# A change to a kernel

A Trainium2 kernel in Tile. Each change is traced through the code before it is run; then its result is given, and at the end why.

## The inputs

From the reference program:

~~~python
D_MODEL = 1024
BATCH = 1
SEQ = 256
DEPTH = 2
HEAD_DIM = 64
EPS = 1e-6
S5_WIDTH = 256
S5_GROUP = 16
S5_GROUPS = S5_WIDTH // S5_GROUP
S5_STATE = 64
CONV_WIDTH = D_MODEL - S5_WIDTH
CONV_HEADS = CONV_WIDTH // HEAD_DIM
CONV_K = 3
IN_EVEN = S5_WIDTH + 3 * CONV_WIDTH
MOBA_HEADS = 4
NSA_HEADS = 12
NSA_KV_HEADS = 2
NSA_GROUP = NSA_HEADS // NSA_KV_HEADS
MOBA_W = MOBA_HEADS * HEAD_DIM
NSA_W = NSA_HEADS * HEAD_DIM
KV_W = NSA_KV_HEADS * HEAD_DIM
IN_ODD = 3 * MOBA_W + NSA_W + 6 * KV_W + 3 * NSA_HEADS
MOBA_BLOCK = 256
MOBA_TOPK = 3
CMP_BLOCK = 32
CMP_STRIDE = 16
CMP_HIDDEN = 256
SEL_BLOCK = 64
SEL_TOPK = 8
WINDOW = 512
Q_BLOCK = 64
FORCED_SCORE = 1e4
N_GROUPS = 4
EXPERTS_PER_GROUP = 4
N_EXPERTS = N_GROUPS * EXPERTS_PER_GROUP
EXPERT_TOPK = 2
EXPERT_FF = 256
kernel_name = 'hybrid_s5_conv_moba_nsa_hmoe'
~~~

The reference program's inputs, by name, type and shape:

~~~text
x: float32 [1, 256, 1024]
ev_norm_mix: float32 [1, 1024]
ev_w_in: float32 [1, 1024, 2560]
ev_w_out: float32 [1, 1024, 1024]
s5_lam_re: float32 [1, 16, 64]
s5_lam_im: float32 [1, 16, 64]
s5_log_dt: float32 [1, 16]
s5_b_re: float32 [1, 16, 64, 16]
s5_b_im: float32 [1, 16, 64, 16]
s5_c_re: float32 [1, 16, 16, 64]
s5_c_im: float32 [1, 16, 16, 64]
s5_d: float32 [1, 256]
s5_w_glu: float32 [1, 256, 256]
conv_w: float32 [1, 3, 768]
conv_b: float32 [1, 768]
od_norm_mix: float32 [1, 1024]
od_w_in: float32 [1, 1024, 2340]
od_w_out: float32 [1, 1024, 1024]
moba_q_norm: float32 [1, 64]
moba_k_norm: float32 [1, 64]
nsa_q_norm: float32 [1, 64]
nsa_kcmp_norm: float32 [1, 64]
nsa_ksel_norm: float32 [1, 64]
nsa_kwin_norm: float32 [1, 64]
cmp_pe_k: float32 [1, 32, 64]
cmp_w1_k: float32 [1, 2048, 256]
cmp_w2_k: float32 [1, 256, 64]
cmp_pe_v: float32 [1, 32, 64]
cmp_w1_v: float32 [1, 2048, 256]
cmp_w2_v: float32 [1, 256, 64]
moe_norm: float32 [2, 1024]
moe_w_group: float32 [2, 1024, 4]
moe_b_group: float32 [2, 4]
moe_w_expert: float32 [2, 1024, 16]
moe_b_expert: float32 [2, 16]
moe_w_gate: float32 [2, 16, 1024, 256]
moe_w_up: float32 [2, 16, 1024, 256]
moe_w_down: float32 [2, 16, 256, 1024]
~~~

## The kernel

This version passes the check below. Parts that the changes do not touch are left out, as marked.

~~~python
import math
from contextlib import ExitStack
import concourse.bass as bass
import concourse.tile as tile
from concourse import mybir
from concourse._compat import with_exitstack
F32 = mybir.dt.float32
F32R = mybir.dt.float32r
BF = mybir.dt.bfloat16
I32 = mybir.dt.int32
AF = mybir.ActivationFunctionType
OP = mybir.AluOpType
AX = mybir.AxisListType
EPS = 1e-6
RND = 12582912.0
LOG2E = 1.4426950408889634
LN2H, LN2L = 0.693359375, -2.12194440e-4
EXPC = (1 / 720, 1 / 120, 1 / 24, 1 / 6, 0.5, 1.0, 1.0)
NEG = -1e30
P = 128
_CST = {}
_SML = {}
_S5 = {}
def _table(d, items):
    o = 0
    for n, w in items:
        d[n] = (o, w)
        o += w
    return o
NCST = _table(_CST, [("tri", 128), ("iota", 64), ("cmask", 128), ("m01", 32), ("blk", 128), ("rep", 192), ("bm", 6), ("first", 16)])
NSM0 = 8 * 3 + 12 + 32 + 128
NSML = _table(_SML, [("ldt", 8), ("lr", 8), ("li", 8), ("trig", 12), ("gcol", 32), ("ident", 128),
                     ("d", 2), ("cw", 18), ("cb", 6), ("gain", 6),
                     ("rb", 40), ("wr", 320), ("pe", 32), ("w2", 256)])
NS5 = _table(_S5, [("b", 256), ("c", 256), ("glu", 512)])
KN = dict(w0=10, w1=6, w2=9, w3=4, ord='T0 S3 C1 M3 E2 Q V-1 D', lo="v" * 14 + "ppvvpppvv" + "p" * 13, y1=3, y3=3, y4=2, y5=3, y7=2, y6=1, yc1=1, yc2=2, yc3=1, qh=9, qa=4, q0=2, ahead=3, dp=(1, 3, 5, 7, 9, 11, 13))
OD_SLABS = [(0, 512), (512, 292), (804, 512), (1316, 512), (1828, 512)]
@with_exitstack
def tile_trunk(ctx: ExitStack, tc: tile.TileContext, x, cst, sml, s5c, ev_w_in, ev_w_out, od_w_in, od_w_out,
               cw1k, cw1v, w_gate, w_up, w_down, out, stop=9):
    nc = tc.nc
    pe, ve, ac, po, sy = nc.tensor, nc.vector, nc.scalar, nc.gpsimd, nc.sync
    cpool = ctx.enter_context(tc.tile_pool(name="consts", bufs=1))
    ring = ctx.enter_context(tc.tile_pool(name="ring", bufs=10))
    big = ctx.enter_context(tc.tile_pool(name="big", bufs=1))
    psum = ctx.enter_context(tc.tile_pool(name="psum", bufs=2, space=bass.MemoryType.PSUM))
    def ps(tag, shape, dt=F32):
        return psum.tile(shape, dt, name=tag, tag=tag, bufs={"acc": 3, "mm": 2, "tp": 2, "o": 1}[tag])
    ctx.enter_context(tc.manual_schedule())
    h = big.tile([P, 2, 1024], F32, name="h")
    S = cpool.tile([P, NSML], F32, name="sml")
    C = cpool.tile([P, NCST], F32, name="cst")
    sy.dma_start(S[:, :NSM0], sml[:, :NSM0])
    for t in range(2):
        sy.dma_start(h[:, t], x[t * P:(t + 1) * P, :])
    def cs(n):
        o, w = _CST[n]
        return C[:, o:o + w]
    def sm(n):
        o, w = _SML[n]
        return S[:, o:o + w]
    ident = sm("ident")
    zero = cpool.tile([P, P], BF, name="zero")
    ve.memset(zero, 0.0)
    spare = cpool.tile([P, 1], F32, name="spare")
    ve.memset(spare, 1.0)
    gcol = sm("gcol").rearrange("p (i c) -> p i c", i=4)
    def slab():
        return ring.tile([P, 2048], F32, name="slab")
    def load_ev(i, parts=1):
        out = []
        for k in range(2):
            s = slab().rearrange("p (i n) -> p i n", i=2)
            n = 2 // parts
            for m in range(parts):
                o = 4 * i + 2 * k + m * n
                sy.dma_start(s[:, m * n:(m + 1) * n], ev_w_in[o:o + n].rearrange("i p n -> p i n"))
            out += [s[:, m].rearrange("p (c n) -> p c n", c=8) for m in range(2)]
        return out
    def load_od(i):
        off, n = OD_SLABS[i]
        out = []
        for k in range(2):
            s = slab()[:, :4 * n]
            sy.dma_start(s, bass.AP(tensor=od_w_in.tensor, offset=od_w_in.offset + off * 1024 + k * 4 * n,
                                    ap=[[8 * n, P], [1, 4 * n]]))
            out.append(s.rearrange("p (c n) -> p c n", c=4))
        return out
    def load_out(src):
        out = []
        for k in range(4):
            s = slab().rearrange("p (c n) -> p c n", c=2)
            sy.dma_start(s, src[k * 2 * P:(k + 1) * 2 * P, :].rearrange("(c p) n -> p c n", p=P))
            out += [s[:, 0], s[:, 1]]
        return out
    def load_expert(l, e, s=None):
        out = []
        for m in range(2):
            v = (slab() if s is None else s[m]).rearrange("p (k c n) -> p k c n", k=2, c=4)
            for k, w in enumerate((w_gate, w_up)):
                sy.dma_start(v[:, k], w[l, e].rearrange("(p c) f -> p c f", c=8)[:, 4 * m:4 * m + 4])
            out.append(v)
        return out
    def load_down(l, e):
        out = []
        for k in range(2):
            s = slab().rearrange("p (c n) -> p c n", c=2)
            sy.dma_start(s, w_down[l, e + k].rearrange("(p c) d -> p c d", c=2))
            out.append(s)
        return out
    MAGIC = float(0x5F3759DF)
    half = [slice(0, 64), slice(64, 128)]
    def rsq2(pool, y, v, shape, eng=None):
        e = eng or ve
        t = [pool.tile(list(shape), F32, name=f"rsq{i}_{len(shape)}_{shape[-1]}", bufs=2) for i in range(2)]
# ... lines 116 to 125 left out
    def sumsq(ss, t):
        junk = big.tile([P, 1024], BF, name="junk")
        ac.activation(junk, h[:, t], AF.Square, accum_out=ss[:, t:t + 1])
    def rstd(ss, eng=None):
        if eng is ac:
            rs, e = big.tile([P, 2], F32, name="rs", bufs=2), [big.tile([P, 2], F32, name=f"rt{i}", bufs=2) for i in range(2)]
            ve.tensor_scalar(ss, ss, 1.0 / 1024, EPS, op0=OP.mult, op1=OP.add)
            ac.activation(e[0], ss, AF.Sqrt)
            ve.reciprocal(rs, e[0])
            ve.tensor_tensor(e[1], rs, rs, op=OP.mult)
            ve.scalar_tensor_tensor(e[1], e[1], -0.5, ss, op0=OP.mult, op1=OP.mult)
            ve.scalar_tensor_tensor(rs, e[1], 1.5, rs, op0=OP.add, op1=OP.mult)
            return rs
        rs = big.tile([P, 2], F32, name="rs", bufs=2)
        (eng or ve).tensor_scalar(ss, ss, 1.0 / 1024, EPS, op0=OP.mult, op1=OP.add)
        rsq2(big, rs, ss, (P, 2), eng)
        return rs
    def new_ss():
        return big.tile([P, 2], F32, name="ss", bufs=2)
    def split(hi, lo, src, eng=None):
        ac.activation(hi, src, AF.Copy)
        (eng or ve).tensor_tensor(lo, src, hi.bitcast(F32), op=OP.subtract)
    def copy(i, o, s):
        if i % 2:
            ac.activation(o, s, AF.Copy)
        else:
            ve.tensor_copy(o, s)
    def col(v, c):
        return v.rearrange("k (p c) -> k c p", c=8)[:, c]
    def h_T(i):
        xh = big.tile([P, 8, 256], F32R, name="xh")
        xl = big.tile([P, 8, 256], F32R, name="xl")
# ... lines 158 to 174 left out
    def warm(n):
        p = ps("tp", [P, 512])
        for _ in range(n):
            pe.matmul(p.rearrange("p (a n) -> p a n", a=4), zero, zero[:, None, :].to_broadcast([P, 4, P]), start=True,
                      stop=True)
    def late_consts():
        nonlocal identb, trib, cmaskb, onesb, wr
        identb = cpool.tile([P, P], BF, name="identb")
        po.tensor_copy(identb, ident)
        trib = cpool.tile([P, P], BF, name="trib")
        po.tensor_copy(trib, cs("tri"))
        cmaskb = cpool.tile([P, P], BF, name="cmaskb")
        po.tensor_copy(cmaskb, cs("cmask"))
        onesb = cpool.tile([P, P], BF, name="onesb")
        po.memset(onesb, 1.0)
        o = _SML["wr"][0]
        wr = S[:, o:o + 400]
# ... lines 192 to 195 left out
    def even():
        wb = 5
        with tc.tile_pool(name="even", bufs=1, reuse_waits="tile") as sp:
            order = [("u", 0), ("u", 1)] + [(k, j) for j in range(6) for k in ("xc", "gc", "gb")]
            W, slabs = {}, {}
            def weights(i):
                if i < 20:
                    wh = sp.tile([P, 8, P], F32R, name="w", bufs=wb)
                    wl = sp.tile([P, 8, P], F32R, name="w", bufs=wb)
                    split(wh, wl, slabs[i // 4][i % 4], po if i > 15 and i % 2 else ve)
                    W[i] = [wh, wl]
# ... lines 207 to 219 left out
            xh, xl, more = h_T(0)
            def mm(i, c0, c1):
                if c0 == 0:
                    W[i].append(ps("mm" if i > 1 else "acc", [P, 256]))
                wh, wl, p = W[i]
                for c in range(c0, c1):
                    for n, (a, b) in enumerate(((wh, xh), (wh, xl), (wl, xh))):
                        pe.matmul(p, a[:, c], b[:, c], start=(c == 0 and n == 0), stop=(c == 7 and n == 2))
                return p
# ... lines 229 to 237 left out
            rB = sp.tile([P, 2, 256], F32, name="rB")
            yh = big.tile([P, 8, 256], F32R, name="yh")
            yl = big.tile([P, 8, 256], F32R, name="yl")
            uT = sp.tile([P, 2, 256], F32, name="uT")
            z = sp.tile([P, 258], F32, name="z")
# ... lines 243 to 248 left out
            for i, (k, j) in enumerate(order):
# ... lines 250 to 255 left out
                        pr = ps("tp", [P, 256])
# ... lines 257 to 265 left out
                elif k == "xc":
                    st["xc"] = sp.tile([P, 256], F32, name="xc")
                    tt(st["xc"], p, rB[:, 1], op=OP.mult)
                elif k == "gc":
                    tt(z[:, 2:], p, st["xc"], op=OP.mult)
                    cv = sp.tile([P, 256], F32, name="cv")
# ... lines 272 to 277 left out
                else:
                    y = sp.tile([P, 256], F32, name="yb")
                    tt(y, p, st["cv"], op=OP.mult)
                    split(yh[:, 2 + j], yl[:, 2 + j], y)
                if i == 18:
                    dense = Dense(lambda: sp.tile([P, 1024], F32R, name="w", bufs=wb), 1024,
# ... lines 284 to 292 left out
    class Dense:
        def __init__(s, alloc, n, units, yh, yl, pool):
            s.alloc, s.n, s.units, s.yh, s.yl, s.pool, s.W, s.done = alloc, n, units, yh, yl, pool, {}, 0
        def weights(s, k):
            while s.done < min(k, len(s.units)):
                _, v, o = s.units[s.done]
                wh, wl = s.alloc(), s.alloc()
                ac.activation(wh, v[:, o:o + s.n], AF.Copy)
                (po if s.done in s.pool else ve).tensor_tensor(wl, v[:, o:o + s.n], wh.bitcast(F32), op=OP.subtract)
                s.W[s.done] = wh, wl
                s.done += 1
        def mm(s, i, t, acc, first, last):
            c = s.units[i][0]
            wh, wl = s.W[i]
            for m, (a, b) in enumerate(((s.yh, wh), (s.yl, wh), (s.yh, wl))):
                for f in range(s.n // 512):
                    pe.matmul(acc[t, f], a[:, c, t * P:(t + 1) * P], b[:, f * 512:(f + 1) * 512],
                              start=(first and m == 0), stop=(last and m == 2))
# ... lines 311 to 323 left out
        def add(s, t, acc):
            for f in range(s.n // 512):
                o = s.units[-1][2] if s.n == 512 else f * 512
                v = h[:, t, o:o + 512]
                ve.tensor_tensor(v, v, acc[t, f], op=OP.add)
    class S5:
        def __init__(s, sp):
            s.sp = sp
        def first(s):
            sp = s.sp
            s.T = T = lambda n, shape=(P, 8), dt=F32: sp.tile(list(shape), dt, name=n)
# ... lines 335 to 359 left out
        def prep(s):
            sp, T = s.sp, s.T
            s.cw = cw = sp.tile([P, NS5], F32, name="s5c")
# ... lines 363 to 369 left out
            def mad(o, a, c, b):
                ts(q_, a, c, None, op0=OP.mult)
                tt(o, q_, b, op=OP.add)
# ... lines 373 to 418 left out
            A = [None] + [T(f"s5a{i}", (P, 2, 8)) for i in range(1, 5)]
# ... lines 420 to 439 left out
            def cmul(o, a, b):
                tt(x1, a, b2(b[:, 0]), op=OP.mult)
                tt(x2, a, b2(b[:, 1]), op=OP.mult)
                tt(o[:, 0], x1[:, 0], x2[:, 1], op=OP.subtract)
                tt(o[:, 1], x1[:, 1], x2[:, 0], op=OP.add)
# ... lines 445 to 449 left out
            def wide(o, v, c):
                for r in range(2):
                    tt(w1[:, r], v[:, r], bc(c[:, 0]), op=OP.mult)
                    tt(w2[:, r], v[:, r], bc(c[:, 1]), op=OP.mult)
                tt(o[:, 0], w1[:, 0], w2[:, 1], op=OP.subtract)
                tt(o[:, 1], w1[:, 1], w2[:, 0], op=OP.add)
# ... lines 456 to 481 left out
        def shuffle(s, uT):
            sp = s.sp
            s.uT = uT
            uS = sp.tile([P, 2, 4, 64], F32, name="uS")
            ve.tensor_copy(uS, uT.rearrange("p i (c s) -> p i s c", s=4))
            s.u4 = u4 = sp.tile([P, 9, 64], F32, name="u4")
            ve.memset(u4[:, 8], 0.0)
            for k in range(4):
                for m in range(4):
                    sy.dma_start(u4[32 * k:32 * k + 32, m:8:4], uS[32 * m:32 * m + 32, :, 3 - k])
        def spread(s, v, i):
            Z = s.Z[i % 2]
            for q in range(2):
                sl, o = slice(64 * q, 64 * q + 64), slice(16 * q, 16 * q + 16)
                copy(q, Z[sl, :, :, o].rearrange("p r a h -> p (r a) h"), v[sl].rearrange("p r a h -> p (r a) h"))
            return Z
        def steps(s):
# ... lines 499 to 501 left out
            def rows(r):
                for q in range(2):
                    sl, o = slice(64 * q, 64 * q + 64), slice(16 * q, 16 * q + 16)
                    copy(q, s.Bk[sl, :, :, o], s.Bc[sl, :, r].rearrange("p k a h -> p a k h"))
# ... lines 506 to 510 left out
                    p = ps("tp", [P, 4, P])
# ... lines 512 to 522 left out
            Z = [s.spread(s.Bc[:, l], l) for l in range(2)]
# ... lines 524 to 534 left out
            pk = [ps("tp", [P, 4, P]) for _ in range(2)]
            def lag(l):
                for i in range(2):
                    f = lambda v: v[:, 4 * i:4 * i + 4].rearrange("p a h -> p (a h)")
                    pe.matmul(pk[i][:, l], f(Z[l][:, 0]), f(Cb[:, 0]), start=True, stop=False)
                    pe.matmul(pk[i][:, l], f(Z[l][:, 1]), f(Cb[:, 1]), start=False, stop=True)
# ... lines 541 to 547 left out
                ve.tensor_tensor(s.K[:, i], pk[i], cs("blk")[:, None, :].to_broadcast([P, 4, P]), op=OP.mult)
# ... lines 549 to 574 left out
            w12 = sp.tile([P, 2, 8, 7, 8], F32, name="s5v", tag="s5ET")
# ... lines 576 to 586 left out
        def finish(s):
            sp = s.sp
            u4 = s.uT.rearrange("p i (c s) -> p i s c", s=4)
            yT = sp.tile([P, 2, 256], F32, name="s5yT", tag="uS")
            p = [ps("tp", [P, 4, 64]) for _ in range(2)]
# ... lines 592 to 595 left out
            for t in range(4):
                Z = s.OZ[t] if t < 2 else s.spread(s.Oc[:, t], t)
# ... lines 598 to 606 left out
        def gated(s, yh, yl):
            sp, yT = s.sp, s.yT
            glu = s.glu.rearrange("p (k m) -> p k m", k=2)
            for m in range(2):
                p = ps("tp", [P, 256])
                for k in range(2):
                    pe.matmul(p, glu[:, k, m * P:(m + 1) * P], yT[:, k], start=(k == 0), stop=(k == 1))
                sg = sp.tile([P, 256], F32, name="s5g", tag=f"s5w{m + 1}")
                ac.activation(sg, p, AF.Sigmoid)
                ve.tensor_tensor(sg, sg, yT[:, m], op=OP.mult)
                split(yh[:, m], yl[:, m], sg)
    def odd():
        with tc.tile_pool(name="odd", bufs=1, reuse_waits="tile") as sp:
            T = lambda n, shape, dt=F32, bufs=1, tag=None: sp.tile(list(shape), dt, name=n, bufs=bufs, tag=tag or n)
# ... lines 621 to 632 left out
            def work():
                for j in list(jobs):
                    if next(j, jobs) is jobs:
                        jobs.remove(j)
# ... lines 637 to 642 left out
            def prep(q):
                if q < 36:
                    s, o, n = pieces[order[q // 4]]
                    if s not in slabs:
                        slabs[s] = load_od(s)
                    v = slabs[s][q % 4 // 2][:, 2 * (q % 2):2 * (q % 2) + 2, o:o + n]
                    w = [wtile()[:, :2 * n].rearrange("p (c n) -> p c n", c=2) for _ in range(2)]
                    split(w[0], w[1], v, po if KN['lo'][q] == 'p' else ve)
                    W[q] = w
# ... lines 652 to 662 left out
                            p = ps("mm", [P, 2, 256])
# ... lines 664 to 674 left out
            def quanta(n):
                for _ in range(n):
                    quantum()
            fl = big.tile([P, 2, 16, 64], F32, name="fl", tag="yh")
# ... lines 679 to 691 left out
            def head_rms(i):
                sq = T("sq", (P, 2, 4, 64), tag="hn", bufs=3)
                s, r = T("hss", (P, 2, 4), bufs=2), T("hrs", (P, 2, 4), bufs=2)
                for t in range(2):
                    ac.activation(sq[:, t], heads(acc[i][t]), AF.Square, scale=rs[:, t:t + 1])
                tr(s[:, :, :, None], sq, axis=AX.X, op=OP.add)
                po.tensor_scalar(s, s, 1.0 / 64, EPS, op0=OP.mult, op1=OP.add)
                rsq2(sp, r, s, (P, 2, 4), po)
                po.tensor_tensor(r, r, rs[:, :, None].to_broadcast([P, 2, 4]), op=OP.mult)
                return r
            kS = [T(f"kS{m}", (P, 2, 2, 256), F32R) for m in range(2)]
            kmS = [T(f"kmS{m}", (P, 4, 256), F32R) for m in range(2)]
            def keys(i):
# ... lines 705 to 707 left out
                N = []
# ... lines 709 to 716 left out
                    p = ps("tp", [P, 2, 2, P])
# ... lines 718 to 741 left out
                p = ps("tp", [P, 2, 2, P])
# ... lines 743 to 757 left out
            def plain_values(i):
                o = vm if i == 8 else vsw.rearrange("p t b n -> p t (b n)")
                for t in range(2):
                    ac.activation(o[:, t], acc[i][t][:, 0:256], AF.Copy, scale=rs[:, t:t + 1])
                if i == 2:
                    for t in range(2):
                        ac.activation(gates[:, t].rearrange("p b k g -> p (b k g)"), acc[2][t][:, 256:292], AF.Sigmoid,
                                      scale=rs[:, t:t + 1])
                yield
            E = big.tile([P, 2048], F32, name="early", tag="yl")
# ... lines 768 to 782 left out
                    p = ps("tp", [P, 2, 2, P])
# ... lines 784 to 796 left out
                p = ps("tp", [P, 2, P])
# ... lines 798 to 801 left out
                p = ps("tp", [P, P])
# ... lines 803 to 814 left out
                p = ps("tp", [P, 512])
# ... lines 816 to 868 left out
                p = ps("tp", [P, 2, 2, P])
# ... lines 870 to 878 left out
            U = [{} for _ in units]
            ready = set()
            O = {}
            def shape(u):
                g, t, k = units[u]
                if g > 5:
                    return [(0, 0), (1, 0)], 256, (t + 1) * P
                if t == 0:
                    return [(0, 0), (0, 1), (1, 0), (1, 1)], P, P
                return [(k, 0), (k, 1)], 256, 256
# ... lines 889 to 904 left out
            def maxima(u):
                parts, w, nk = shape(u)
                mx = U[u]["m"] = T("mx", (P, 4), bufs=3)[:, :len(parts)]
                tr(mx[:, :, None], U[u]["s"].rearrange("p (q n) -> p q n", n=w)[:, :, :nk], axis=AX.X, op=OP.max,
                   negate=True)
            def exps(u):
                parts, w, nk = shape(u)
                su, pr = T("su", (P, 4), bufs=3)[:, :len(parts)], T("pr", (P, 512), bufs=3)
                for q in range(len(parts)):
                    ac.activation(pr[:, q * nk:(q + 1) * nk], U[u]["s"][:, q * w:q * w + nk], AF.Exp,
                                  bias=U[u]["m"][:, q:q + 1], accum_out=su[:, q:q + 1])
                U[u].update(su=su, pr=pr)
# ... lines 917 to 932 left out
            def turned(u):
                parts, w, nk = shape(u)
                n = len(parts) * nk
                p, pT = ps("tp", [P, 512]), T("pT", (P, 512), bufs=3)
                for c in range(n // P):
                    pe.transpose(p[:, c * P:(c + 1) * P], U[u]["pr"][:, c * P:(c + 1) * P], ident)
                ac.activation(pT[:, :n], p[:, :n], AF.Copy)
                U[u]["pT"] = pT
            def values(u):
# ... lines 942 to 960 left out
                if t == 1:
                    if g < 6:
                        for k in range(2):
                            pe.matmul(o[half[k]], vpad[:, k, g], pcT[g][:, k], start=False, stop=True,
                                      skip_group_check=True, tile_position=(0, 64 * k))
                    c = (2 + g) % 8
                    split(yh[:, c], yl[:, c], o)
# ... lines 968 to 972 left out
            for j in range(16):
                for i in range(2):
                    pe.matmul(ph[half[i]], fl[:, i, j], w1[i][j // 8][:, j % 8], start=(j == 0), stop=(j == 15),
                              tile_position=(0, 64 * i))
                if j % 4 == 3:
                    work()
            jobs.append(compressed(ph))
            quanta(KN['qa'])
            yh = big.tile([P, 8, 256], F32R, name="yh")
            yl = big.tile([P, 8, 256], F32R, name="yl")
            dense, nd = None, 0
            for i in range(-3, nu + 1):
                for c in KN['ord'].split():
                    if c == 'Q':
                        quanta(1 + KN['q0'] if i == -3 else 1)
                    elif c == 'D':
                        if dense and nd < 8 and nd in ready:
                            dense.weights(nd + KN['ahead'])
                            for t in range(2):
                                dense.mm(nd, t, low, nd == 0, nd == 7)
                            nd += 1
                    else:
# ... lines 995 to 997 left out
                if nq == 36 and not dense and not jobs:
# ... lines 999 to 1002 left out
                    dense.weights(2)
                    low = {(t, 0): ps("mm", [P, 512]) for t in range(2)}
            while nd < 8:
                dense.weights(nd + KN['ahead'])
                for t in range(2):
                    dense.mm(nd, t, low, nd == 0, nd == 7)
                nd += 1
            for t in range(2):
# ... lines 1011 to 1014 left out
    def moe(l, out_of):
        with tc.tile_pool(name=f"moe{l}", bufs=1, reuse_waits="tile") as sp:
            T = lambda n, shape, dt=F32, bufs=1: sp.tile(list(shape), dt, name=n, bufs=bufs)
            tt, ts, tr, stt = ve.tensor_tensor, ve.tensor_scalar, ve.tensor_reduce, ve.scalar_tensor_tensor
            gcl = gcol[:, 2 + l]
            xT = big.tile([P, 8, 256], F32, name="xT", tag="yh")
            xh = big.tile([P, 2, 8, P], F32R, name="xh")
            xl = big.tile([P, 2, 8, P], F32R, name="xl")
            Gs = T("Gs", (P, 2, 192), F32R)
            po.memset(Gs.bitcast(F32), 0.0)
            L = T("L", (P, 2, 20))
            rb = sm("rb").rearrange("p (l n) -> p l n", l=2)[:, l]
            ss = new_ss()
            p = ps("mm", [P, 2, 96])
            for t in range(2):
                q = [ps("acc", [P, 4, P]) for k in range(2)]
                for k in range(2):
                    for c in range(4):
                        pe.transpose(q[k][:, c], col(h[:, t], 4 * k + c), ident)
                sumsq(ss, t)
                for k in range(2):
                    copy(t * k, xT[:, 4 * k:4 * k + 4, t * P:(t + 1) * P], q[k])
            for t in range(2):
                for c in range(8):
                    o = 20 * (8 * l + c)
                    pe.matmul(p[:, t], xT[:, c, t * P:(t + 1) * P], wr[:, o:o + 96], start=(c == 0), stop=(c == 7))
            rs = rstd(ss, ac)
            for t in range(2):
                ve.scalar_tensor_tensor(L[:, t], p[:, t, 0:20], rs[:, t:t + 1], rb, op0=OP.mult, op1=OP.add)
                v = h[:, t].rearrange("k (p c) -> k c p", c=8)
                ac.activation(xh[:, t], v, AF.Copy)
                po.tensor_tensor(xl[:, t], v, xh[:, t].bitcast(F32), op=OP.subtract)
            gl = L[:, :, 0:4]
            el = L[:, :, 4:20].rearrange("p t (g e) -> p t g e", g=4)
            v5 = L.rearrange("p t (s i) -> p (t s) i", i=4)
            vi = v5[:, :, :, None].to_broadcast([P, 10, 4, 4])
            vj = v5[:, :, None, :].to_broadcast([P, 10, 4, 4])
            beat = T("beat", (P, 10, 4, 2, 4))
            tt(beat[:, :, :, 1], vj, vi, op=OP.is_equal)
            tt(beat[:, :, :, 0], vj, vi, op=OP.is_gt)
            tt(beat[:, :, :, 1], beat[:, :, :, 1],
               cs("first").rearrange("p (i j) -> p i j", i=4)[:, None].to_broadcast([P, 10, 4, 4]), op=OP.mult)
            rank = T("rank", (P, 2, 5, 4))
            tr(rank.rearrange("p t s i -> p (t s) i")[:, :, :, None], beat, axis=AX.XY, op=OP.add)
            og = T("og", (P, 2, 4))
            ts(og, rank[:, :, 0], 0.5, None, op0=OP.is_lt)
            re = rank[:, :, 1:5]
            ogb = og[:, :, :, None].to_broadcast([P, 2, 4, 4])
            M = T("M", (P, 2, 4, 4), BF)
            for t in range(2):
                stt(M[:, t], re[:, t], 1.5, ogb[:, t], op0=OP.is_lt, op1=OP.mult)
            Mf = M.rearrange("p t g e -> p t (g e)")
            warm(KN['w2'])
            pc = ps("mm", [P, 3, 16])
            pe.matmul(pc[:, 0], trib, Mf[:, 0], start=True, stop=True)
            pe.matmul(pc[:, 1], onesb, Mf[:, 0], start=True, stop=False)
            pe.matmul(pc[:, 1], trib, Mf[:, 1], start=False, stop=True)
            for t in range(2):
                pe.matmul(pc[:, 2], onesb, Mf[:, t], start=(t == 0), stop=(t == 1))
            sl = T("sl", (P, 2, 16))
            ve.scalar_tensor_tensor(sl, pc[:, 0:2], 1.0, Mf, op0=OP.add, op1=OP.mult)
            Pm = T("Pm", (P, 2, 16, 64), F32R)
            def places(g):
                for t in range(2):
                    tt(Pm[:, t, 4 * g:4 * g + 4], sl[:, t, 4 * g:4 * g + 4, None].to_broadcast([P, 4, 64]),
                       cs("iota")[:, None, :].to_broadcast([P, 4, 64]), op=OP.is_equal)
            places(0)
            nmax = T("nmax", (P, 1), I32)
            tr(nmax, pc[:, 2], axis=AX.X, op=OP.max)
            gm, ge = T("gm", (P, 2, 1)), T("ge", (P, 2, 4))
            tr(gm, gl, axis=AX.X, op=OP.max)
            tt(ge, gl, gm.to_broadcast([P, 2, 4]), op=OP.subtract)
            O = T("O", (P, 2, 2, 4, 4))
            for t in range(2):
                stt(O[:, 0, t], re[:, t], 0.5, ogb[:, t], op0=OP.is_lt, op1=OP.mult)
            tt(O[:, 1], M, O[:, 0], op=OP.subtract)
            Of = O.rearrange("p k t g e -> p k t (g e)")
            ov, m = T("ov", (P, 2, 2, 16)), T("m", (P, 2, 2))
            tt(ov, Of, L[:, None, :, 4:20].to_broadcast([P, 2, 2, 16]), op=OP.mult)
            tr(m[:, :, :, None], ov, axis=AX.X, op=OP.add)
            w = T("w", (P, 4, 2))
            tt(w[:, 0], m[:, 1], m[:, 0], op=OP.subtract)
            ac.activation(ge, ge, AF.Exp)
            ac.activation(w[:, 0], w[:, 0], AF.Exp)
            places(1)
            tr(w[:, 1, :, None], ge, axis=AX.X, op=OP.add)
            ts(w[:, 2], w[:, 0], 1.0, None, op0=OP.add)
            tt(w[:, 1], w[:, 1], w[:, 2], op=OP.mult)
            ve.reciprocal(w[:, 2], w[:, 1])
            tt(w[:, 3], w[:, 2], w[:, 0], op=OP.mult)
            tt(ov, Of, w[:, 2:4, :, None].to_broadcast([P, 2, 2, 16]), op=OP.mult)
            Gf = T("G", (P, 2, 16))
            tt(Gf, ov[:, 0], ov[:, 1], op=OP.add)
            for o, v in ((0, Gf), (32, rs[:, :, None])):
                n = v.shape[2]
                ve.tensor_copy(Gs[:, :, o:o + n], v)
                tt(Gs[:, :, o + n:o + 2 * n], v, Gs[:, :, o:o + n].bitcast(F32), op=OP.subtract)
            gs, rsl = T("gs", (P, 8)), T("rsl", (P, 8))
            PT = T("PT", (P, 8, 2, P), F32R)
            pair = lambda t, j: Pm[:, t, 2 * j:2 * j + 2].rearrange("p e s -> p (e s)")
            def gates():
                p = ps("tp", [P, 512])
                for j in range(8):
                    for t in range(2):
                        pe.matmul(p[:, 34 * j:34 * j + 192], pair(t, j), Gs[:, t], start=(t == 0), stop=(t == 1))
                for k in range(2):
                    v = p[64 * k:64 * k + 64]
                    d = bass.AP(tensor=v.tensor, offset=v.offset + k, ap=[v.ap[0], [36, 8], [16, 2]])
                    tr(gs[64 * k:64 * k + 64, :, None], d, axis=AX.X, op=OP.add)
                d = bass.AP(tensor=p.tensor, offset=p.offset + 32, ap=[p.ap[0], [34, 8], [1, 2]])
                tr(rsl[:, :, None], d, axis=AX.X, op=OP.add)
                tt(gs, gs, rsl, op=OP.mult)
            xgs = {}
            def gather(g, c0, c1):
                if c0 == 0:
                    xgs[g] = T("xg", (P, 8, 256), bufs=2)
                for c in range(c0, c1):
                    if c % 2 == 0:
                        p = ps("tp", [P, 2, 256])
                    n = 0
                    for v in (xh, xl):
                        for t in range(2):
                            pe.matmul(p[:, c % 2], v[:, t, c], Pm[:, t, 4 * g:4 * g + 4].rearrange("p e s -> p (e s)"),
                                      start=(n == 0), stop=(n == 3))
                            n += 1
                    for d in (c - 1, c) if c % 2 else ():
                        if c % 4 == 1:
                            ac.activation(xgs[g][:, d], p[:, d % 2], AF.Copy, scale=gcl[:, d:d + 1])
                        else:
                            ts(xgs[g][:, d], p[:, d % 2], gcl[:, d:d + 1], None, op0=OP.mult)
            def ptrans(g):
                p = ps("tp", [P, 2, 2, P])
                for jj in range(2):
                    for t in range(2):
                        pe.transpose(p[:, jj, t], pair(t, 2 * g + jj).bitcast(F32), ident)
                ac.activation(PT[:, 2 * g:2 * g + 2], p, AF.Copy)
            wgu, wd, pgu, ys = {}, {}, {}, {}
            def loads(j):
                if j not in wgu:
                    wgu[j] = [load_expert(l, 2 * j + k) for k in range(2)]
                if j:
                    wd[j - 1] = load_down(l, 2 * j - 2)
            def up(j):
                pgu[j] = p = ps("mm", [P, 2, 256])
                for c in range(8):
                    for k in range(2):
                        o = (2 * (j % 2) + k) * 64
                        pe.matmul(p[64 * k:64 * k + 64], xgs[j // 2][:, c, o:o + 64], wgu[j][k][c // 4][:, :, c % 4],
                                  start=(c == 0), stop=(c == 7), tile_position=(0, 64 * k))
            def act(j):
                p = pgu.pop(j)
                si = T("si", (P, 256), bufs=2)
                ac.activation(si, p[:, 0], AF.Silu, scale=rsl[:, j:j + 1])
                a = T("act", (P, 2, P), bufs=2)
                ve.scalar_tensor_tensor(a, p[:, 1].rearrange("k (p c) -> k c p", c=2), gs[:, j:j + 1],
                                        si.rearrange("k (p c) -> k c p", c=2), op0=OP.mult, op1=OP.mult)
                return a
            def turn(j, a):
                pt = ps("tp", [P, 2, P])
                for c in range(2):
                    pe.transpose(pt[:, c], a[:, c], ident)
                aT = T("aT", (P, 2, P), bufs=2)
                ve.tensor_copy(aT, pt)
                return aT
            def down(j, f):
                if f == 0:
                    ys[j] = [big.tile([P, 2, 512], F32R, name=n + "p", tag=n) for n in ("yh", "yl")]
                py = ps("acc" if f else "o", [P, 512])
                for c in range(2):
                    for k in range(2):
                        pe.matmul(py[half[k]], aT[:, c, half[k]], wd[j][k][:, c, f * 512:(f + 1) * 512],
                                  start=(c == 0), stop=(c == 1), tile_position=(0, 64 * k))
                split(ys[j][0][:, f], ys[j][1][:, f], py)
            def scatter(j, f):
                yh, yl = ys[j]
                q = [ps("acc", [P, 512]) for t in range(2)]
                for n, v in enumerate((yh, yl)):
                    for t in range(2):
                        pe.matmul(q[t], PT[:, j, t], v[:, f], start=(n == 0), stop=(n == 1))
                for t in range(2):
                    v = h[:, t, f * 512:(f + 1) * 512]
                    tt(v, v, q[t], op=OP.add)
                    if out_of and j == 7:
                        sy.dma_start(out[t * P:(t + 1) * P, f * 512:(f + 1) * 512], v)
            warm(KN['w3'])
            loads(0)
            loads(1)
            wgu[2] = [load_expert(l, 4 + k, [T(f"slab{k}{m}", (P, 2048)) for m in range(2)]) for k in range(2)]
            gather(0, 0, 4)
            for g in (2, 3):
                places(g)
            gather(0, 4, 8)
            gates()
            ptrans(0)
            up(0)
            cnt = nc.values_load(nmax[0:1, 0:1], min_val=0, max_val=256)
            with tc.If(cnt > 64):
                overflow(sp, l, xT, sl, Gf, rs, T("xg", (P, 8, 256), bufs=2))
            a = act(0)
            for j in range(8):
                g = j // 2
                if j < 6:
                    loads(j + 2)
                elif j == 6:
                    wd[7] = load_down(l, 14)
                if j < 7:
                    up(j + 1)
                aT = turn(j, a)
                if j:
# ... lines 1224 to 1227 left out
                if more:
                    gather(g + 1, 0, 4)
                down(j, 0)
                if j:
                    scatter(j - 1, 1)
                down(j, 1)
                if more:
                    gather(g + 1, 4, 8)
                elif g < 3:
                    ptrans(g + 1)
            scatter(7, 0)
            scatter(7, 1)
    def overflow(sp, l, xT, sl, Gf, rs, xfree):
        T = lambda n, shape, dt=F32, bufs=1: sp.tile(list(shape), dt, name=n, bufs=bufs)
        tt = ve.tensor_tensor
        G2 = T("G2", (P, 2, 16))
        ve.scalar_tensor_tensor(G2, sl, 65.0, Gf, op0=OP.is_ge, op1=OP.mult)
        tt(G2, G2, rs[:, :, None].to_broadcast([P, 2, 16]), op=OP.mult)
        for c in range(8):
            ve.tensor_scalar(xT[:, c], xT[:, c], gcol[:, 2 + l, c:c + 1], None, op0=OP.mult)
        with tc.For_i(0, 16, 1) as e:
            fw = [big.tile([P, 2048], F32, name="fw0", tag="yl"), xfree.rearrange("p c n -> p (c n)")]
            for k, src in enumerate((w_gate, w_up)):
                po.dma_start(fw[k], src[l, bass.ds(e, 1)].rearrange("o (p c) f -> (o p) (c f)", c=8))
            aTs = []
            for t in range(2):
                p = ps("acc", [P, 2, 256])
                for k in range(2):
                    for c in range(8):
                        pe.matmul(p[:, k], xT[:, c, t * P:(t + 1) * P], fw[k][:, c * 256:(c + 1) * 256],
                                  start=(c == 0), stop=(c == 7))
                si = T("si", (P, 256), bufs=2)
                ac.activation(si, p[:, 0], AF.Silu, scale=rs[:, t:t + 1])
                act = T("act", (P, 2, P), bufs=2)
                ve.scalar_tensor_tensor(act, p[:, 1].rearrange("k (p c) -> k c p", c=2),
                                        G2[:, t, bass.ds(e, 1)], si.rearrange("k (p c) -> k c p", c=2),
                                        op0=OP.mult, op1=OP.mult)
                pt = ps("tp", [P, 2, P])
                for c in range(2):
                    pe.transpose(pt[:, c], act[:, c], ident)
                aT = T("aT", (P, 2, P), bufs=2)
                ve.tensor_copy(aT, pt)
                aTs.append(aT)
            fd = big.tile([P, 2048], F32, name="fd", tag="yl")
            po.dma_start(fd, w_down[l, bass.ds(e, 1)].rearrange("o (p c) d -> (o p) (c d)", c=2))
            for t in range(2):
                for f in range(2):
                    py = ps("acc", [P, 512])
                    for c in range(2):
                        pe.matmul(py, aTs[t][:, c], fd[:, c * 1024 + f * 512:c * 1024 + (f + 1) * 512],
                                  start=(c == 0), stop=(c == 1))
                    v = h[:, t, f * 512:(f + 1) * 512]
                    tt(v, v, py, op=OP.add)
# ... lines 1281 to 1285 left out
    if stop > 3:
        moe(1, True)
    if stop in (1, 3):
        for t in range(2):
            sy.dma_start(out[t * P:(t + 1) * P, :], h[:, t])
def _layout(i):
    import numpy as np
    f = {k: np.asarray(v) for k, v in i.items()}
    z = np.float32
    k = np.arange(P)
    cst = np.zeros((P, NCST), z)
    def put(a, table, name, v):
        o, w = table[name]
        a[:, o:o + w] = np.asarray(v, z).reshape(P, w)
    put(cst, _CST, "tri", k[:, None] < k[None, :])
    put(cst, _CST, "iota", np.broadcast_to(1 + np.arange(64), (P, 64)))
    put(cst, _CST, "cmask", np.where(k[None, :] <= k[:, None], 0.0, NEG))
    t = k[:, None, None] + 128 * np.arange(2)[None, :, None]
    n = np.arange(16)[None, None, :]
    put(cst, _CST, "m01", (16 * n + 31 <= t) & (n < 15))
    put(cst, _CST, "blk", k[:, None] // 32 == k[None, :] // 32)
    put(cst, _CST, "first", np.broadcast_to((np.arange(4)[None, :] < np.arange(4)[:, None]).ravel(), (P, 16)))
    m = np.arange(192)[None, :]
    put(cst, _CST, "rep", k[:, None] == 64 + 32 * (m // 96) + m % 16)
    put(cst, _CST, "bm", k[:, None] // 16 == np.arange(6)[None, :])
    sml = np.zeros((P, NSML), z)
    qp = lambda v: v.reshape(8, 2, 64).transpose(1, 2, 0)
    put(sml, _SML, "ident", np.eye(P))
    trig = [(0.0, -1 / 3628800), (1 / 362880, 1 / 40320), (-1 / 5040, -1 / 720), (1 / 120, 1 / 24), (-1 / 6, -0.5),
            (1.0, 1.0)]
    put(sml, _SML, "trig", np.broadcast_to(np.array(trig).ravel(), (P, 12)))
    put(sml, _SML, "lr", qp(f["s5_lam_re"][0]))
    put(sml, _SML, "li", qp(f["s5_lam_im"][0]))
    put(sml, _SML, "ldt", qp(np.broadcast_to(f["s5_log_dt"][0][:, None], (16, 64))))
    put(sml, _SML, "d", f["s5_d"][0].reshape(2, P).T)
    put(sml, _SML, "cw", f["conv_w"][0].reshape(3, 6, P).transpose(2, 0, 1))
    put(sml, _SML, "cb", f["conv_b"][0].reshape(6, P).T)
    put(sml, _SML, "gain", np.stack([np.tile(f[n_][0], 2) for n_ in (
        "moba_q_norm", "moba_k_norm", "nsa_q_norm", "nsa_kcmp_norm", "nsa_ksel_norm", "nsa_kwin_norm")], 1))
    put(sml, _SML, "rb", np.broadcast_to(np.concatenate([f["moe_b_group"], f["moe_b_expert"]], 1).ravel(), (P, 40)))
    wr = np.concatenate([f["moe_w_group"], f["moe_w_expert"]], 2)
    put(sml, _SML, "wr", wr.reshape(2, P, 8, 20).transpose(1, 0, 2, 3))
    put(sml, _SML, "pe", np.stack([f[n_][0].reshape(16, P).T for n_ in ("cmp_pe_k", "cmp_pe_v")], 1))
    put(sml, _SML, "w2", np.stack([f[n_][0].reshape(2, P, 64).transpose(1, 0, 2)
                                   for n_ in ("cmp_w2_k", "cmp_w2_v")], 1))
    s5c = np.zeros((P, NS5), z)
    for nm, perm in (("b", (0, 1, 2)), ("c", (0, 2, 1))):
        v = np.stack([f[f"s5_{nm}_{r}"][0].transpose(perm).reshape(8, 2, 64, 16) for r in ("re", "im")])
        put(s5c, _S5, nm, v.transpose(2, 3, 0, 1, 4))
    put(s5c, _S5, "glu", f["s5_w_glu"][0].reshape(2, P, 256).transpose(1, 0, 2))
    gns = np.stack([f["ev_norm_mix"][0], f["od_norm_mix"][0], f["moe_norm"][0], f["moe_norm"][1]])
    put(sml, _SML, "gcol", gns.reshape(4, P, 8).transpose(1, 0, 2))
    ec = [np.arange(256)] + [b + 128 * j + k for j in range(6) for b in (256, 1792, 1024)]
    ev = f["ev_w_in"][0][:, np.concatenate(ec)].reshape(P, 8, 20, P).transpose(2, 0, 1, 3).reshape(20, P, 1024)
    heads = np.concatenate([768 + (kv * 6 + g) * 64 + np.arange(64) for g in range(6) for kv in range(2)])
    oc = np.concatenate([np.arange(a, b) for a, b in ((1536, 1920), (2048, 2176), (1920, 2048), (2176, 2340))]
                        + [heads, np.arange(768)])
    ow = f["od_w_in"][0][:, oc].reshape(P, 8, 2340)
    od = np.concatenate([ow[:, :, o:o + n_].ravel() for o, n_ in OD_SLABS])
    rows = np.concatenate([256 + (kv * 6 + g) * 64 + np.arange(64) for g in range(6) for kv in range(2)]
                          + [np.arange(256)])
    evo = f["ev_w_out"][0][np.concatenate([np.arange(256, 1024), np.arange(256)])]
    return {"x": f["x"][0], "cst": cst, "sml": sml, "s5c": s5c, "ev_w_in": ev, "ev_w_out": evo,
            "od_w_in": od, "od_w_out": f["od_w_out"][0][rows], "cw1k": f["cmp_w1_k"][0],
            "cw1v": f["cmp_w1_v"][0], "w_gate": f["moe_w_gate"], "w_up": f["moe_w_up"],
            "w_down": f["moe_w_down"]}
def kernel(**inputs):
# ... lines 1353 to 1357 left out
    for name, a in _layout(inputs).items():
        a = np.ascontiguousarray(a)
        arrays[f"in_{name}_dram"] = a
        args.append(nc.dram_tensor(f"in_{name}_dram", a.shape, mybir.dt.from_np(a.dtype), kind="ExternalInput").ap())
    args.append(nc.dram_tensor("out_0_dram", (256, 1024), F32, kind="ExternalOutput").ap())
# ... lines 1363 to 1367 left out
~~~

## The check

Each version is built for the chip and then run in the instruction-level simulator with its race detector on. The run must end, and the outputs must be finite and agree with the reference within bounds. A version can fail by a data race, a semaphore race, a deadlock, NaN or inf, wrong values, a read of memory that it has not written, or a refusal by the build. The simulator fills memory that was never written with NaN and refuses most reads of bytes that still belong to an earlier tile. Tile gives a tile its slot at its first write; tiles of one tag take their slots in the order in which the code first writes them, while other ready work may be reordered; a deadlock over slots is found when the kernel is built.

## Change 1, to the kernel above

~~~diff
--- before.py
+++ after.py
@@ -27,7 +27,7 @@
         d[n] = (o, w)
         o += w
     return o
-NCST = _table(_CST, [("tri", 128), ("iota", 64), ("cmask", 128), ("m01", 32), ("blk", 128), ("rep", 192), ("bm", 6), ("first", 16)])
+NCST = _table(_CST, [("tri", 128), ("iota", 64), ("cmask", 128), ("m01", 32), ("blk", 128), ("rep", 192), ("bm", 6), ("first", 16), ("sel", 20)])
 NSM0 = 8 * 3 + 12 + 32 + 128
 NSML = _table(_SML, [("ldt", 8), ("lr", 8), ("li", 8), ("trig", 12), ("gcol", 32), ("ident", 128),
                      ("d", 2), ("cw", 18), ("cb", 6), ("gain", 6),
@@ -1025,25 +1025,31 @@
             L = T("L", (P, 2, 20))
             rb = sm("rb").rearrange("p (l n) -> p l n", l=2)[:, l]
             ss = new_ss()
-            p = ps("mm", [P, 2, 96])
+            part, pT = ps("mm", [P, 2, P]), T("pT", (P, 2, P))
             for t in range(2):
                 q = [ps("acc", [P, 4, P]) for k in range(2)]
                 for k in range(2):
                     for c in range(4):
                         pe.transpose(q[k][:, c], col(h[:, t], 4 * k + c), ident)
                 sumsq(ss, t)
+                v = h[:, t].rearrange("k (p c) -> k c p", c=8)
+                if t == 0:
+                    ac.activation(xh[:, t], v, AF.Copy)
                 for k in range(2):
                     copy(t * k, xT[:, 4 * k:4 * k + 4, t * P:(t + 1) * P], q[k])
+                if t:
+                    rs = rstd(ss, ac)
+                    ac.activation(xh[:, t], v, AF.Copy)
+                po.tensor_tensor(xl[:, t], v, xh[:, t].bitcast(F32), op=OP.subtract)
+            p = ps("tp", [P, 2, 32])
             for t in range(2):
                 for c in range(8):
-                    o = 20 * (8 * l + c)
-                    pe.matmul(p[:, t], xT[:, c, t * P:(t + 1) * P], wr[:, o:o + 96], start=(c == 0), stop=(c == 7))
-            rs = rstd(ss, ac)
-            for t in range(2):
+                    o, g = 20 * (8 * l + c), 32 * (c % 4)
+                    pe.matmul(part[g:g + 32, t], wr[:, o:o + 32], xT[:, c, t * P:(t + 1) * P], start=(c < 4), stop=(c > 3),
+                              tile_position=(0, g))
+                ve.tensor_copy(pT[:, t], part[:, t])
+                pe.matmul(p[:, t, 0:20], pT[:, t], cs("sel"), start=True, stop=True)
                 ve.scalar_tensor_tensor(L[:, t], p[:, t, 0:20], rs[:, t:t + 1], rb, op0=OP.mult, op1=OP.add)
-                v = h[:, t].rearrange("k (p c) -> k c p", c=8)
-                ac.activation(xh[:, t], v, AF.Copy)
-                po.tensor_tensor(xl[:, t], v, xh[:, t].bitcast(F32), op=OP.subtract)
             gl = L[:, :, 0:4]
             el = L[:, :, 4:20].rearrange("p t (g e) -> p t g e", g=4)
             v5 = L.rearrange("p t (s i) -> p (t s) i", i=4)
@@ -1081,34 +1087,33 @@
             places(0)
             nmax = T("nmax", (P, 1), I32)
             tr(nmax, pc[:, 2], axis=AX.X, op=OP.max)
-            gm, ge = T("gm", (P, 2, 1)), T("ge", (P, 2, 4))
-            tr(gm, gl, axis=AX.X, op=OP.max)
-            tt(ge, gl, gm.to_broadcast([P, 2, 4]), op=OP.subtract)
-            O = T("O", (P, 2, 2, 4, 4))
-            for t in range(2):
-                stt(O[:, 0, t], re[:, t], 0.5, ogb[:, t], op0=OP.is_lt, op1=OP.mult)
-            tt(O[:, 1], M, O[:, 0], op=OP.subtract)
-            Of = O.rearrange("p k t g e -> p k t (g e)")
-            ov, m = T("ov", (P, 2, 2, 16)), T("m", (P, 2, 2))
-            tt(ov, Of, L[:, None, :, 4:20].to_broadcast([P, 2, 2, 16]), op=OP.mult)
-            tr(m[:, :, :, None], ov, axis=AX.X, op=OP.add)
-            w = T("w", (P, 4, 2))
-            tt(w[:, 0], m[:, 1], m[:, 0], op=OP.subtract)
-            ac.activation(ge, ge, AF.Exp)
-            ac.activation(w[:, 0], w[:, 0], AF.Exp)
-            places(1)
-            tr(w[:, 1, :, None], ge, axis=AX.X, op=OP.add)
-            ts(w[:, 2], w[:, 0], 1.0, None, op0=OP.add)
-            tt(w[:, 1], w[:, 1], w[:, 2], op=OP.mult)
-            ve.reciprocal(w[:, 2], w[:, 1])
-            tt(w[:, 3], w[:, 2], w[:, 0], op=OP.mult)
-            tt(ov, Of, w[:, 2:4, :, None].to_broadcast([P, 2, 2, 16]), op=OP.mult)
-            Gf = T("G", (P, 2, 16))
-            tt(Gf, ov[:, 0], ov[:, 1], op=OP.add)
-            for o, v in ((0, Gf), (32, rs[:, :, None])):
-                n = v.shape[2]
-                ve.tensor_copy(Gs[:, :, o:o + n], v)
-                tt(Gs[:, :, o + n:o + 2 * n], v, Gs[:, :, o:o + n].bitcast(F32), op=OP.subtract)
+            O, Gf = T("O", (P, 2, 2, 4, 4)), T("G", (P, 2, 16))
+            def gate_values():
+                gm, ge = T("gm", (P, 2, 1)), T("ge", (P, 2, 4))
+                tr(gm, gl, axis=AX.X, op=OP.max)
+                tt(ge, gl, gm.to_broadcast([P, 2, 4]), op=OP.subtract)
+                for t in range(2):
+                    stt(O[:, 0, t], re[:, t], 0.5, ogb[:, t], op0=OP.is_lt, op1=OP.mult)
+                tt(O[:, 1], M, O[:, 0], op=OP.subtract)
+                Of = O.rearrange("p k t g e -> p k t (g e)")
+                ov, m = T("ov", (P, 2, 2, 16)), T("m", (P, 2, 2))
+                tt(ov, Of, L[:, None, :, 4:20].to_broadcast([P, 2, 2, 16]), op=OP.mult)
+                tr(m[:, :, :, None], ov, axis=AX.X, op=OP.add)
+                w = T("w", (P, 4, 2))
+                tt(w[:, 0], m[:, 1], m[:, 0], op=OP.subtract)
+                ac.activation(ge, ge, AF.Exp)
+                ac.activation(w[:, 0], w[:, 0], AF.Exp)
+                tr(w[:, 1, :, None], ge, axis=AX.X, op=OP.add)
+                ts(w[:, 2], w[:, 0], 1.0, None, op0=OP.add)
+                tt(w[:, 1], w[:, 1], w[:, 2], op=OP.mult)
+                ve.reciprocal(w[:, 2], w[:, 1])
+                tt(w[:, 3], w[:, 2], w[:, 0], op=OP.mult)
+                tt(ov, Of, w[:, 2:4, :, None].to_broadcast([P, 2, 2, 16]), op=OP.mult)
+                tt(Gf, ov[:, 0], ov[:, 1], op=OP.add)
+                for o, v in ((0, Gf), (32, rs[:, :, None])):
+                    n = v.shape[2]
+                    ve.tensor_copy(Gs[:, :, o:o + n], v)
+                    tt(Gs[:, :, o + n:o + 2 * n], v, Gs[:, :, o:o + n].bitcast(F32), op=OP.subtract)
             gs, rsl = T("gs", (P, 8)), T("rsl", (P, 8))
             PT = T("PT", (P, 8, 2, P), F32R)
             pair = lambda t, j: Pm[:, t, 2 * j:2 * j + 2].rearrange("p e s -> p (e s)")
@@ -1201,12 +1206,14 @@
             loads(1)
             wgu[2] = [load_expert(l, 4 + k, [T(f"slab{k}{m}", (P, 2048)) for m in range(2)]) for k in range(2)]
             gather(0, 0, 4)
+            gather(0, 4, 8)
+            up(0)
+            gate_values()
+            places(1)
+            gates()
+            ptrans(0)
             for g in (2, 3):
                 places(g)
-            gather(0, 4, 8)
-            gates()
-            ptrans(0)
-            up(0)
             cnt = nc.values_load(nmax[0:1, 0:1], min_val=0, max_val=256)
             with tc.If(cnt > 64):
                 overflow(sp, l, xT, sl, Gf, rs, T("xg", (P, 8, 256), bufs=2))
@@ -1305,6 +1312,7 @@
     put(cst, _CST, "m01", (16 * n + 31 <= t) & (n < 15))
     put(cst, _CST, "blk", k[:, None] // 32 == k[None, :] // 32)
     put(cst, _CST, "first", np.broadcast_to((np.arange(4)[None, :] < np.arange(4)[:, None]).ravel(), (P, 16)))
+    put(cst, _CST, "sel", k[:, None] % 32 == np.arange(20)[None, :])
     m = np.arange(192)[None, :]
     put(cst, _CST, "rep", k[:, None] == 64 + 32 * (m // 96) + m % 16)
     put(cst, _CST, "bm", k[:, None] // 16 == np.arange(6)[None, :])
~~~

### Trace

1. Hunks in order.
 - `_CST` gains `("sel", 20)`: `NCST` goes from 694 to 714 floats.
 - Router: `part` (tag "mm", `[P, 2, P]`) replaces `p`. There is a new `pT` in the moe pool, and `p` moves to tag "tp" as `[P, 2, 32]`. The `xh`, `xl` and `rs` work moves into the transpose loop. Matmuls go to column tiles `g` = 0, 32, 64, 96, followed by a fold with `cs("sel")`.
 - The gate arithmetic moves into `gate_values()`, and `places(1)` leaves that spot. `O` and `Gf` stay outside.
 - The tail order becomes `gather(0, 0, 4)`, `gather(0, 4, 8)`, `up(0)`, `gate_values()`, `places(1)`, `gates()`, `ptrans(0)`, then places 2 and 3.
 - `_layout` puts "sel" as `k % 32 == n`.

2. Is the new constant loaded and correct? `cst` is allocated with `NCST` columns, and `put` reshapes a 128x20 mask. The offset of "sel" is 694 and it ends at 714. The DMA that fills `C` is in the lines left out, so its extent cannot be read here; no fault is charged to it.

3. Are the router's numbers right? `wr[:, o:o + 32]` is K=128 by M=32, `xT[:, c, ...]` is 128x128, and the output is 32x128.
 - For l=0, c=0: `o`=0, `g`=0, start. For c=4: `o`=80, `g`=0, no start, stop. For l=1, c=7: `o`=300, reading to 332, inside the 400-wide view.
 - Rows 20 to 31 of each strip take neighbouring weights or "pe" values. The rows of "sel" with `k % 32` from 20 to 31 are zero, so those finite products vanish.
 - The fold `pT[:, t]` (K=128 strips, M=128 tokens) times "sel" sums the four strips, each already holding c and c+4. The total is all eight chunks.

4. Do the four open groups in one bank destroy each other? The PSUM page of the Trainium skill says that a first matmul clears written-bits over the bank times the 32-partition quadrants it writes. Each `g` is its own quadrant, so c=1's start at 32 leaves quadrant 0 alone. The t=1 starts clear bits over t=0's columns, but t=0 is finished and data is kept. Closed by `start=(c < 4)` with `g = 32 * (c % 4)`. All four also share one row tile, `tile_position=(0, g)`, so the row-tile collision does not arise.

5. Does VectorE read `part[:, 0]` while TensorE writes `part[:, 1]` in the same bank? Both touch one tile, and Tile orders same-bank accesses of two engines within a tensor. In code order, TensorE's t=0 fold already waits for `pT[:, 0]` before its t=1 matmuls. The later read `p[:, 0, 0:20]` and the t=1 fold write are again one tile, so they are ordered.

6. Are `rs` and `ss` ready when moved? At t=1, `sumsq(ss, 1)` precedes `rstd(ss, ac)`, and t=0's column was written on the first trip. `rs` exists before `L` uses it. `xh[:, t]` precedes its bitcast read in `xl`. Both halves are written before `gather`.

7. Slot order. Tag "mm" has two slots: `part`, `pc`, then `pgu[0]` on `part`'s slot, whose last reader is the `pT` copy. `pgu[1]` later takes `pc`'s slot, whose last reader is `tr(nmax, pc[:, 2], ...)`, earlier in VectorE order. Tag "tp": the router's `p` is read by the `L` lines before a later tile needs its slot. No cycle appears.

8. Space, from visible tiles, in bytes per partition.
 - Ring 81920; big about 43392 (five 8192 tiles, junk 2048, small ones 384); consts about 7616 before.
 - The moe pool before is about 76032, with slabs 32768, `xg` 16384, `Pm` and `PT` 8192 each.
 - The sum is 208960 against about 208 KiB. Growth is 1024 for `pT` and 96 padded for "sel", giving 210080. It fits by what is visible; unseen small tiles leave this slightly open.

9. Does `gate_values()` find its operands? `re`, `ogb`, `M`, `L`, `gl` are all written before, and `Gs` is filled in its last loop, ahead of `gates()`. The `rs` pair goes to 32 and 33; the rest of `Gs` is zeroed by `po.memset`. `overflow` reads `Gf` after this. Closed.

10. Does `up(0)` before the gates need anything late? It reads `xgs[0]`, complete after both gathers (`places(0)` precedes them), and `wgu[0]` from `loads(0)`. `act(0)`, which needs `rsl` and `gs`, still follows `gates()`. Closed.

11. Is every part of `Pm` written when `gates()` reads it? `places(g)` writes `Pm[:, t, 4 * g:4 * g + 4]`. By the time of the call, `places(0)` and `places(1)` have been issued, covering experts 0 to 7. Inside `gates()`: `for j in range(8)` with `pair(t, j)` = `Pm[:, t, 2 * j:2 * j + 2]`.
 - j=0 reads experts 0,1: written. j=3 reads 6,7: written.
 - j=4 reads 8,9: the writer is `places(2)`. j=7 reads 14,15: the writer is `places(3)`.
 
 The old text ran `for g in (2, 3): places(g)` before `gates()`; the new text runs it after `ptrans(0)`.

12. Could a later write be ordered ahead of this read? Dependencies follow the code's order: the matmuls at j=4..7 come first, and the `places(2)` writes become write-after-read behind them. So waiting cannot cure it. `Pm` is one tile with one slot, first written by `places(0)`; no memset covers it. `ptrans(0)` reads only j=0,1, so it is unaffected.

13. What does the read meet? On the first moe call, columns for experts 8 to 15 of `Pm` hold either never-written bytes (NaN) or bytes left by the even pool's tiles. The simulator refuses most reads of an earlier tile's bytes. These values would enter `p` in `gates()`, then `gs` and `rsl`, so NaN would follow if the read were let through.

14. Weighing. The unwritten read of `Pm` in `gates()` is certain on every schedule, already in the first moe layer. The unseen `C` load and the unseen small tiles are only possibilities and rank below it. NaN downstream is the secondary form of the same fault. The forecast is a refusal for reading memory that was never written or still holds another tile's data.

Verdict before the run: it reads memory that it has not written, or goes out of bounds (chance of passing: 3 in 100).

### Result

The version read memory that it had not written, or went out of bounds.

~~~text
RuntimeError: Attempt to read data for sbuf tensor Pm_1615 (id: 187) accessed memory that's potentially conflicting with
  - s5Z1_84 (line 334, id: 13)
~~~

## Trying a fix

Step 11 found it. The message's `Pm_1615` is the `Pm` that `gates()` reads at j=4 to 7 before `places(2)` and `places(3)`; `s5Z1_84` is the earlier tile whose bytes still lie there. Both writers must precede the call.

~~~diff
--- before.py
+++ after.py
@@ -1210,9 +1210,8 @@
             up(0)
             gate_values()
-            places(1)
+            for g in (1, 2, 3):
+                places(g)
             gates()
             ptrans(0)
-            for g in (2, 3):
-                places(g)
             cnt = nc.values_load(nmax[0:1, 0:1], min_val=0, max_val=256)
             with tc.If(cnt > 64):
~~~

All 16 expert columns of `Pm` are now written before any of the eight `pair(t, j)` reads, while `up(0)` and `gate_values()` keep their new places. No tile is added, so the space total and the slot order stay as they were. What remains open is a second fault that the refusal hid, chiefly in the left-out load of "sel" or in the new router; both look sound, so a pass is likely. Chance of passing: 90 in 100.

The patched version passed the check.

The pass confirms that writing every column of `Pm` ahead of `gates()` ends the refusal, and that the check finds no other fault in the router or the gate values. The patched version was not run on a chip. The patch cures the fault: it keeps the early `up(0)` and the late `gate_values()`, and gives up only the placing of `places(2)` and `places(3)` after `ptrans(0)`. The try called the load of "sel" sound although its lines are left out; only the pass supports that.

## Why change 1 failed

The rule that decides is that most reads may not meet bytes of an earlier tile; the check's statement gives it, and the message applies it. A wait cannot stand in for the missing writes, because dependencies follow the code's order.

Before the change, `for g in (2, 3): places(g)` stood ahead of `gates()`, and that order alone protected the read.

A chip would meet the fault too (not run). By the code, stale bytes would stand where one-hot columns should be, and would enter `gs` and `rsl` at j = 4 to 7, which scale experts 8 to 15 in `act(j)`.

The trace in hindsight. Step 11 decided it, step 12 showed that no wait could help, and step 13 foresaw the form of the refusal. Steps 11 and 12 hold. The NaN that steps 13 and 14 expect downstream follows only from bytes never written; the message names bytes of an earlier tile, from which wrong values follow but not necessarily NaN. The recount agrees: 694 + 20 = 714 constants, a last router slice of 300 to 332 within 400, and 208960 + 1120 = 210080 visible bytes of the about 208 KiB there are.

Step 2 left the `C` load open because its lines are left out, and step 8 left unseen tiles open. The patched version keeps both, so its pass settles them for the build and the simulator. That step 13's earlier bytes lay in the even pool is likely, not shown: the message names the tile but not its pool. The trace charged no second fault, and the run showed none.

To carry over. When calls that each fill part of one tile are reordered around a reader of that tile, match every part that the reader touches to a write issued earlier in the code.
